# A change to a kernel

A Trainium2 kernel in raw Bass. Each change is traced through the code before it is run; then its result is given, and at the end why.

## The inputs

From the reference program:

~~~python
D_MODEL = 2048
BATCH = 1
SEQ = 128
DEPTH = 2
DEC_BATCH = 1
DEC_SEQ = 128
PAST_LEN = 128
GRID_W = 64
N_MIXERS = 2
N_HEADS = 16
HEAD_DIM = D_MODEL // N_HEADS
NA_ROWS_MAX = 8
NA_COLS = 16
RPB_R = 2 * NA_ROWS_MAX - 1
RPB_C = 2 * NA_COLS - 1
S5_CH = 16
S5_GROUPS = D_MODEL // S5_CH
S5_P = 64
Q_BLOCK = 128
EPS = 1e-6
DT_MIN = 0.001
DT_MAX = 0.1
kernel_name = "hybrid_na_s5_prefix_denoise_step"
_drawn_inputs = setup_inputs
def setup_inputs(seed: int = 0) -> dict:
    key = jax.random.key(seed)
    ks = jax.random.split(key, 32)
    f32 = jnp.float32
    d = D_MODEL
    sd = d ** -0.5
    def nrm(k, shape, s=1.0):
        return jax.random.normal(k, shape, f32) * s
    n_idx = jnp.arange(S5_P, dtype=f32)
    return {
        "x_prompt": nrm(ks[0], (BATCH, SEQ, d)),
        "x_sample": nrm(ks[1], (DEC_BATCH, DEC_SEQ, d)),
        "cache_l0_k": nrm(ks[2], (DEC_BATCH, PAST_LEN, N_HEADS, HEAD_DIM)),
        "cache_l0_v": nrm(ks[3], (DEC_BATCH, PAST_LEN, N_HEADS, HEAD_DIM)),
        "state_l1_s5": nrm(ks[4], (DEC_BATCH, 2, 2, S5_GROUPS, S5_P), 0.5),
        "c": nrm(ks[5], (DEC_BATCH, d)),
        "c_ctx": nrm(ks[6], (d,)),
        "l0_norm_g": 1.0 + nrm(ks[7], (d,), 0.1),
        "l0_w_ada": nrm(ks[8], (d, 3 * d), 0.5 * sd),
        "l0_b_ada": nrm(ks[9], (3 * d,), 0.01),
        "l0_w_in": nrm(ks[10], (d, 4 * d), sd),
        "l0_rpb": nrm(ks[11], (N_HEADS, RPB_R, RPB_C), 0.1),
        "l0_w_out": nrm(ks[12], (d, d), sd),
        "l1_norm_g": 1.0 + nrm(ks[13], (d,), 0.1),
        "l1_w_ada": nrm(ks[14], (d, 3 * d), 0.5 * sd),
        "l1_b_ada": nrm(ks[15], (3 * d,), 0.01),
        "l1_w_in": nrm(ks[16], (d, 2 * d), sd),
        "l1_a_re": -0.5 + nrm(ks[17], (2, S5_GROUPS, S5_P), 0.01),
        "l1_a_im": jnp.pi * n_idx + nrm(ks[18], (2, S5_GROUPS, S5_P), 0.01),
        "l1_log_dt": jax.random.uniform(ks[19], (2, S5_GROUPS), f32,
                                        minval=math.log(DT_MIN), maxval=math.log(DT_MAX)),
        "l1_b_re": nrm(ks[20], (2, S5_GROUPS, S5_P, S5_CH), (2.0 * S5_CH) ** -0.5),
        "l1_b_im": nrm(ks[21], (2, S5_GROUPS, S5_P, S5_CH), (2.0 * S5_CH) ** -0.5),
        "l1_c_re": nrm(ks[22], (2, S5_GROUPS, S5_CH, S5_P), (2.0 * S5_P) ** -0.5),
        "l1_c_im": nrm(ks[23], (2, S5_GROUPS, S5_CH, S5_P), (2.0 * S5_P) ** -0.5),
        "l1_d": nrm(ks[24], (d,)),
        "l1_w_glu": nrm(ks[25], (d, d), sd),
        "l1_b_glu": nrm(ks[26], (d,), 0.01),
        "l1_w_out": nrm(ks[27], (d, d), sd),
        "final_norm_g": 1.0 + nrm(ks[28], (d,), 0.1),
    }
def setup_inputs(seed=0):
    import zlib
    import numpy as np
    out = dict(_drawn_inputs(seed))
    spreads = {}
    factors = {'cache_l0_k': 2.937,
     'l0_b_ada': 4.257,
     'l0_rpb': 64.0,
     'l1_b_ada': 3.047,
     'l1_a_re': 20.615,
     'l1_b_glu': 64.0,
     'l1_c_re': 3.219,
     'l1_c_im': 3.234}
    for name, (base, spread) in spreads.items():
        noise = np.random.default_rng([zlib.crc32(name.encode()), seed]).standard_normal(out[name].shape)
        drawn = base * np.exp(spread * noise) if base else spread * noise
        out[name] = __import__('jax').numpy.asarray(drawn.astype(out[name].dtype))
    for name, factor in factors.items():
        out[name] = (out[name] * factor).astype(out[name].dtype)
    return out
~~~

## The kernel

This version passes the check below. Parts that the changes do not touch are left out, as marked.

~~~python
import math
from contextlib import ExitStack
import concourse.bass as bass
from concourse import mybir
import numpy as np
F32 = mybir.dt.float32
F32R = mybir.dt.float32r
ALU = mybir.AluOpType
ACT = mybir.ActivationFunctionType
AX = mybir.AxisListType.X
P = 128
D = 2048
KT = D // P
NS = 2
BN = 512
CK = 4
NCK = KT // CK
# ... lines 18 to 21 left out
GRID_W, NA_COLS, NA_ROWS = 64, 16, 8
NEG = -1e30
S5G, S5P, S5C = 128, 64, 16
CH = 4
NCH = P // CH
# ... lines 27 to 33 left out
B_IN0, B_OUT0, B_IN1, B_GLU, B_OUT1, B_END = 0, 16, 20, 28, 32, 36
EARLY = 8
E_SLOTS = 6
N_EARLY = EARLY * NCK
T_IN0 = 3
UB = 2 * NCK
NU = B_END * UB
AHEAD = 3
TG = KT // 2
STAGES = (B_IN0, B_OUT0, B_IN1, B_GLU, B_OUT1)
def table_units(n):
# ... lines 45 to 50 left out
    return tuple(UB * B_OUT0 + u for u in steps)
# ... lines 52 to 56 left out
def ada_beside(b):
    return T_IN0 <= b < 15 or B_OUT0 <= b < B_OUT0 + 4
GATE0, SHIFT1, SCALE1, GATE1 = range(4)
FIN_B = (7, 11, 15, B_IN1)
B_TURNS = B_GLU
ORDER_AT = tuple(UB * (B_IN1 + 1 + w) + 4 for w in range(NW))
# ... lines 63 to 86 left out
Y_AT = tuple(x + (4, 4, 3, 4)[w] for w, x in enumerate(HY_AT))
X_AT = ((), tuple(UB * B_OUT0 + u for u in (-4, -2, -1, 1, 1, 2, 3, 4)),
        tuple(UB * B_IN1 + u for u in (0, 0, 0, 1, 2, 3, 4, 5)),
# ... lines 90 to 108 left out
def pairs_at(g):
    return tuple(p for p in range(N_EARLY // 2) if (g == 0 or 2 * g - 3.2 <= pair_unit(p) - 0.25) and pair_unit(p) - 0.25 < 2 * g - 1.2)
def table_bank(n, half):
    return 5 if n < 2 else 5 + half
def c_slot(n):
    return (n % 2, n // 2 + 1) if n < 8 else (n % 4, n // 4 + (3 if n % 4 < 2 else -1))
def s5_at(starts, n, k):
    return next(((w, k - x) for w, x in enumerate(starts) if 0 <= k - x < n), None)
def quarters_at(starts, k):
    return [(w, q) for w, x in enumerate(starts) for q in range(4) if x + (q // 2 if w == NW - 1 else q) == k]
def outputs_at(k):
    return [(w, k - x) for w, x in enumerate(Y_AT) if 0 <= k - x < 4]
def ahead(k):
    return [(i, g) for i, units in enumerate(X_AT) for g, x in enumerate(units) if x == k]
# ... lines 123 to 130 left out
    return next((hb for hb in range(4) if k == (32 * hb + ATT_HB[i] if hb else ATT_0[i])), None)
def splits_at(k):
    last = UB * (B_END - 1)
    if k < 29:
        return {21: (22,), 22: (23, 24), 23: (25,), 24: (26, 27), 25: (28,), 26: (29, 30), 27: (31,), 28: (32,)}.get(k, ())
    if k < last - 2:
        return (k + 4,)
    return {last - 2: (last + 2, last + 3), last - 1: (last + 4, last + 5), last: (last + 6, last + 7)}.get(k, ())
def acc_bank(b):
# ... lines 140 to 145 stand in the diff
    return sum(x <= b for x in FIN_B)
def ada_order(b):
    return sum(ada_beside(x) for x in range(b))
def build(nc, d):
    with ExitStack() as ctx:
        K = 1024
        def at(name, shape, off, dt=F32):
            return nc.alloc_sbuf_tensor_at(name, shape, dt, offset=16512 + off)
        def sem(name):
            return ctx.enter_context(nc.semaphore(name))
        raw = at("raw", [P, 4, CK * BN], 0)
# ... lines 157 to 162 stand in the diff
        X = at("X", [P, NS, D], 112 * K)
        gate = at("gate", [P, NS, D], 128 * K)
        WA = at("WA", [P, NS, D], 144 * K)
        m = 160 * K
        const = at("const", [P, 2 * P + 2 * KT], m)
        ident = const[:, 0:P]
        bT = const[:, P:P + 96].rearrange("p (a i) -> p a i", i=4)
        gT = const[:, P + 96:2 * P].rearrange("p (l k) -> p l k", k=KT)
        condT = const[:, 2 * P:].rearrange("p (k s) -> p k s", s=NS)
        coef = at("coef", [P, NW, 2, 2, 2 * GW], m + 2 * K)
        shT = at("shT", [P, 2, KT, NS], m + 6 * K + 768)
        gsT = at("gsT", [P, 2, KT, NS], m + 7 * K + 256)
        stat = at("stat", [P, 32], m + 7 * K + 640)
        modt = at("modt", [P, 64], m + 7 * K + 768)
        cT32 = at("cT32", [P, KT, 32], m + 8 * K)
# ... lines 178 to 181 left out
        early = [at(f"early{i}", [P, CK * BN], x) for i, x in enumerate((112 * K, 120 * K, ar, ar + 8 * K))]
# ... lines 183 to 207 left out
        ctab = [at(f"ctab{i}", [P, 2, CH, GQ, S5C], x) for i, x in enumerate((64 * K, 68 * K, ar, ar + 4 * K))]
# ... lines 209 to 213 left out
        hy = [at(f"hy{i}", [P, 2, 8, NCH, NS], x) for i, x in enumerate((ar + 16 * K, ar + 20 * K, ar + 24 * K, m + 8 * K))]
# ... lines 215 to 220 left out
        Y = at("Y", [P, NS, D], 48 * K)
# ... lines 222 to 224 left out
        ps = ctx.enter_context(nc.psum_tensor("ps", [P, 8, BN], F32))
        band_d = nc.dram_tensor("band_scratch", (NW, 4, 4, 2, S5C, NDL * S5C), F32).ap()
        bt_d = nc.dram_tensor("btab_scratch", (NW, P, NR * 2 * P), F32).ap()
        ct_d = nc.dram_tensor("ctab_scratch", (NW, P, 4, 2 * CH * GQ * S5C), F32).ap()
        u_d = nc.dram_tensor("u_scratch", (NS * P, D), F32).ap()
        x_keep = nc.dram_tensor("x_keep", (P, NS * D), F32).ap()
        gate_d = nc.dram_tensor("gate_rows", (2, NS * D), F32).ap()
        y_d = nc.dram_tensor("y_scratch", (NS * P, D), F32).ap()
        s_const, s_pole, s_x = sem("const_in"), sem("poles_in"), sem("x_in")
# ... lines 234 to 246 stand in the diff
        s_ang, s_exp, s_pow = sem("s5_angles"), sem("s5_exp"), sem("s5_powers")
        s_pwb, s_pwc = sem("b_powers"), sem("c_powers")
        s_btm, s_btT, s_bs = sem("b_table"), sem("b_tr"), sem("b_staged")
        s_bsout = [sem(f"b_stored{i}") for i in range(2)]
        s_ctm, s_ends, s_bbm = sem("c_table"), sem("c_ends"), sem("bb_ready")
        s_ctout, s_dm, s_f = sem("c_stored"), sem("skip_in"), sem("s5_factors")
        s_band, s_bandsb, s_bandd, s_bandout = sem("band_pe"), sem("band_sb"), sem("band_d"), sem("band_stored")
        s_attin, s_kvout = sem("att_in"), sem("kv_out")
        s_qT, s_qTsb, s_kT, s_kTsb = sem("qT_pe"), sem("qT_sb"), sem("kT_pe"), sem("kT_sb")
        s_sc, s_sub, s_prob = sem("scores"), sem("scores_shifted"), sem("probs")
        s_pT, s_pTsb, s_pv, s_og = sem("pT_pe"), sem("pT_sb"), sem("pv"), sem("gated_o")
# ... lines 258 to 276 left out
        def entering(w, q):
            xs = slice(16 * q, 16 * q + 16)
            first = h0[:, w, :, xs].rearrange("p i (x s) -> p i x s", s=NS)
            src = sb[:, w % 2, 0:NCH - 1, :, xs].rearrange("p k i (x s) -> p i x k s", s=NS)
            return hy[q], first, src
        def wait_evacuated(eng, b):
            if b < B_OUT0:
                eng.wait_ge(s_evA, NS * (b + 1))
            elif b < B_IN1:
                eng.wait_ge(s_evV, NS * (b - B_OUT0 + 1))
            elif b < B_GLU:
                eng.wait_ge(s_evA, NS * (B_OUT0 + b - B_IN1 + 1))
            else:
                eng.wait_ge(s_evV, NS * (B_IN1 - B_OUT0 + b - B_GLU + 1))
# ... lines 291 to 296 stand in the diff
        def chain(eng, s):
            n = [0]
            def mark(ins):
                n[0] += 1
                ins.then_inc(s, 1)
                eng.wait_ge(s, n[0])
            return mark
        @block.sync
        def _(sp):
            for st in range(NS):
                sp.dma_start(WA[:, st], d["x"][st]).then_inc(s_x, 16)
            def b_table_quarter(n):
                if n == 0:
                    for half in range(2):
                        sp.wait_ge(s_bsout[half], 16 * NQ)
                    sp.wait_ge(s_ctout, 16 * NQ)
                    sp.wait_ge(s_bandout, 128 * NW)
                if n >= 4:
                    sp.wait_ge(s_S, n - 3)
                sp.dma_start(btab[:, n % 4].rearrange("p r i c -> p (r i c)"),
                             bt_d[n // 4, :, n % 4 * 4 * 2 * P:(n % 4 + 1) * 4 * 2 * P]).then_inc(s_bt[n % 4], 16)
            def store_u(w):
                for st in range(NS):
                    sp.wait_ge(s_evA, NS * (B_OUT0 + w) + st + 1)
                    sp.dma_start(u_d[st * P:(st + 1) * P, w * BN:(w + 1) * BN], ub[w % 2][:, st]).then_inc(s_ubout[w % 2], 16)
            def load_u(w):
                sp.wait_ge(s_ubout[w % 2], 32 * (w // 2 + 1))
                if w == 0:
                    sp.wait_ge(s_adaout, GATE1 + 1)
                else:
                    sp.wait_ge(s_u2p, 2 * w)
                for gh in range(2):
                    for st in range(NS):
                        src = u_d[st * P:(st + 1) * P, w * BN:(w + 1) * BN]
                        sp.dma_start(u2[gh * M2 + st:(gh + 1) * M2:NS],
                                     src.rearrange("(k t) (e g c) -> k t e g c", t=CH, e=2, g=2)[:, :, :, gh]).then_inc(s_u2, 16)
            for g in range(B_END * NCK):
# ... lines 334 to 336 left out
                for e in [2 * p + i for p in pairs_at(g) for i in range(2)]:
                    if e >= E_SLOTS:
                        sp.wait_ge(s_ada0, e - E_SLOTS + 1)
                    dst, landed = early_slot(e)
                    sp.dma_start(dst, d["wada"][e // NCK, :, e % NCK]).then_inc(landed, 16)
                if g >= 4:
                    sp.wait_ge(s_wused, 2 * (g - 3))
                slot = w_slot(g)[0]
                sp.dma_start(raw[:, slot], d["w"][g]).then_inc(s_raw[slot], 16)
                for w in range(NW):
                    if g == NCK * (B_IN1 + w + 1) + 3:
# ... lines 348 to 362 stand in the diff
            sp.dma_start(d["y"][1, :, 0:2 * BN], X[:, 1, 0:2 * BN]).then_inc(s_out, 16)
            sp.wait_ge(s_out, 48)
        @block.gpsimd
        def _(pool):
            seq = chain(pool, s_pool)
            for name, dst in (("ldt", tmp[:, 0]), ("are", tmp[:, 1]), ("aim", tmp[:, 2])):
                pool.dma_start(dst, d[name]).then_inc(s_pole, 16)
            pool.dma_start(dm[:], d["dm"][0]).then_inc(s_dm, 16)
# ... lines 371 to 386 left out
            def quarter(n):
                w = n // 4
                if n >= 1 and n % 4 == 0:
                    store_bands(w - 1)
                    pool.dma_start(dm[:], d["dm"][w]).then_inc(s_dm, 16)
                pool.wait_ge(s_bbm, n + 1)
                if n >= 1:
                    pool.wait_ge(s_band, n)
                    pool.wait_ge(s_ctout, 16 * n)
                seq(nc.gpsimd.tensor_copy(bbf[fwd], bb[fwd]))
                seq(nc.gpsimd.tensor_copy(bbb[bwd], bb[bwd]))
# ... lines 398 to 403 stand in the diff
                    last = nc.gpsimd.tensor_scalar(ce[:, 1, j], par[:, 3], -1.0, None, ALU.mult)
                    if j == 0:
                        seq(last)
                last.then_inc(s_ends, 1)
                pool.wait_ge(s_ends, n + 1)
                pool.wait_ge(s_ctm, 2 * (n + 1))
                pool.dma_start(ct_d[w, :, n % 4].rearrange("p (i x) -> p i x", i=2),
                               ce[:, :, 1:CH + 1].rearrange("p i t g c -> p i (t g c)")).then_inc(s_ctout, 16)
# ... lines 412 to 428 left out
            def gate_load(lay):
                pool.dma_start(gate[:].rearrange("p s c -> p (s c)"), gate_d[lay].partition_broadcast(P)).then_inc(s_gatein, 16)
            def attention_inputs(hb):
                for name, dst in (("bias", bias_b), ("kcT", kc_b), ("vc", vc_b)):
                    pool.dma_start(dst[:], d[name][hb]).then_inc(s_attin, 16)
            gate_bias(0)
            b_inputs(0)
            c_inputs(0)
            for hb in range(NH // HB):
                if hb >= 1:
# ... lines 439 to 455 stand in the diff
            pool.wait_ge(s_kvout, 16 * 8)
            for st in range(NS):
                pool.dma_start(X[:, st], d["x"][st]).then_inc(s_x2in, 16)
            quarter(12)
            for i in range(1, 4):
                quarter(12 + i)
            store_bands(NW - 1)
            for half in range(2):
                pool.wait_ge(s_bsout[half], 16 * NQ)
            for w in range(NW):
                for src, dst, ri, sign in ((0, 0, 0, 1.0), (0, 1, 1, 1.0), (1, 0, 1, -1.0), (1, 1, 0, 1.0)):
                    o = coef[:, w, dst, src].rearrange("p (x s) -> p x s", s=NS)
                    power = apw[:, ri, CH, w * GW:(w + 1) * GW].unsqueeze(2).to_broadcast([P, GW, NS])
                    last = nc.gpsimd.tensor_scalar(o, power, sign, None, ALU.mult)
                    if (w, src, dst) != (NW - 1, 1, 1):
# ... lines 471 to 496 left out
            def entering_backward(w):
# ... lines 498 to 500 left out
                for q in range(4):
# ... lines 502 to 506 left out
                    pool.wait_ge(s_wused, HY_AT[w] + q + 1)
                    dst, first, src = entering(w, q)
                    nc.gpsimd.tensor_copy(dst[S5P:P, :, :, NCH - 1], first[S5P:P])
                    nc.gpsimd.tensor_copy(dst[S5P:P, :, :, 0:NCH - 1], src[S5P:P, :, :, ::-1]).then_inc(s_hyb, 1)
# ... lines 511 to 540 left out
            gate_load(1)
# ... lines 542 to 549 left out
        def _(pe):
            mm = nc.tensor.matmul
            tr = nc.tensor.transpose
            def ada_tile(kt, rhs):
                for j in range(4):
                    last = mm(ps[32 * j:32 * j + 32, 4], cT32[:, kt], rhs[:, j * BN:(j + 1) * BN],
                              start=kt == 0, stop=kt == KT - 1)
                return last
            pe.wait_ge(s_cond, 1)
            def ada_early(p):
                for e in (2 * p, 2 * p + 1):
                    c = e // NCK
                    if e % NCK == 0 and c >= 1:
                        pe.wait_ge(s_adasb, c)
                        pe.wait_ge(s_adaEout, c)
                    src, landed = early_slot(e)
                    pe.wait_ge(landed, 16 * (e // E_SLOTS + 1))
                    for i in range(CK):
                        kt = e % NCK * CK + i
                        for j in range(4):
                            c0 = i * BN + j * P
                            last = mm(ps[32 * j:32 * j + 32, 4, 0:P], cT32[:, kt], src[:, c0:c0 + P],
                                      start=kt == 0, stop=kt == KT - 1)
                    last.then_inc(s_ada0, 1)
# ... lines 574 to 578 left out
            def tables(k):
                for n in range(NQ):
                    units = table_units(n)
                    for half in range(2):
                        if k == transposed_at(n)[half]:
                            if half == 0:
# ... lines 585 to 589 left out
                                if n >= 3:
                                    pe.wait_ge(s_og, 2 * min(n // 3, 4))
# ... lines 592 to 597 left out
                            if n < 2:
                                pe.wait_ge(s_xlo, (k + 2) // T_IN0 + 1)
                                if half == 1:
                                    pe.wait_ge(s_bs, 2 * n + 1)
                            for r in range(2):
                                for ri in range(2):
                                    c0 = (2 * r + ri) * P
                                    src = bt[:, ri, 4 * half + 2 * r:4 * half + 2 * r + 2].rearrange("p e c -> p (e c)")
                                    last = tr(ps[:, table_bank(n, half), c0:c0 + P], src, ident[:])
                            last.then_inc(s_btT, 1)
                    if k == units[3]:
# ... lines 609 to 615 left out
                        for half in range(2):
                            for ri in range(2):
                                for j in range(4):
                                    lhs = (bbf, bbb)[half][:, ri, 2 * j:2 * j + 2].rearrange("p e c -> p (e c)")
                                    j0 = (0, 2)[half]
                                    rhs = ce[:, ri, j0:j0 + CH].rearrange("p s (j e) c -> p e s j c", e=2)[:, :, :, j]
                                    out = ps[32 * j:32 * j + 32, table_bank(n, 0), half * P:(half + 1) * P]
# ... lines 623 to 625 left out
            def transposed(i, g):
                n = TG * i + g
                src = (WA, WA, WA, Y, WA)[i]
                if i == 0:
                    pe.wait_ge(s_xn, g // 2 + 1)
                if i == 1:
                    pe.wait_ge(s_og, 2 * (g // 2 + 1) if g < 4 else 8)
# ... lines 633 to 652 left out
                for k in range(2):
                    for st in range(NS):
                        last = tr(ps[:, x_bank(n), (2 * k + st) * P:(2 * k + st + 1) * P],
                                  src[:, st, (2 * g + k) * P:(2 * g + k + 1) * P], ident[:])
                last.then_inc(s_tp, 1)
            def unit(k0, b, u):
# ... lines 659 to 662 left out
                elif u == 0 and b >= T_IN0:
                    wait_evacuated(pe, b - 3 if b in (T_IN0, T_IN0 + 1, B_TURNS + 3, B_TURNS + 4) else b - 2)
                pe.wait_ge(s_lo, k0 + 1)
                if u == UB - 1 and (B_OUT0 <= b < B_IN1 or b >= B_OUT1):
# ... lines 667 to 670 left out
                last.then_inc(s_wused, 1)
            def products(k0, b, u, streams):
                hi, slot = whi_at(k0), w_slot(k0 // 2)[0]
                for k in range(2):
                    kt = 2 * u + k
                    for st in streams:
                        acc = ps[:, acc_bank(b) + st]
                        mm(acc, xhi[:, kt, st], hi[:, k], start=kt == 0, stop=False)
                        mm(acc, xhi[:, kt, st], wlo[:, slot, k0 % 2, k], start=False, stop=False)
                        last = mm(acc, xlo[:, kt, st], hi[:, k], start=False, stop=kt == KT - 1)
# ... lines 681 to 689 left out
            def q_or_k(src, dst_bank, s):
                for st in range(NS):
                    for h in range(HB):
                        last = tr(ps[:, dst_bank + st, h * P:(h + 1) * P], src[:, st, h * P:(h + 1) * P], ident[:])
                last.then_inc(s, 1)
            def attention(k, b):
                hb = attention_at(k, "q")
                if hb is not None:
# ... lines 698 to 700 left out
                    if hb >= 1:
                        pe.wait_ge(s_og, 2 * hb)
# ... lines 703 to 749 left out
                        last = mm(ps[:, 6, c], pT[:, 2, c], vc_b[:, c], start=False, stop=True)
                    last.then_inc(s_pv, 1)
            def modulation(b, u):
                if b in (FIN_B[SHIFT1], FIN_B[SCALE1]) and u == 3:
                    pe.wait_ge(s_adasb, EARLY + fins(b) - 1)
                    pe.wait_ge(s_sub, 3 * (b // 4 + 1))
                    for i in range(4):
# ... lines 757 to 763 stand in the diff
                        if n == KT * SHIFT1:
# ... lines 765 to 772 stand in the diff
                    pe.wait_ge(s_adaout, fins(B_END))
                else:
                    pe.wait_ge(s_uTsb, 2 * w)
                for i in range(2):
                    for v in range(4):
                        last = tr(ps[:, 5 + i, v * P:(v + 1) * P], u2p[:, 4 * i + v], ident[:])
                    last.then_inc(s_uT, 1)
            def s5_sums(w, q):
# ... lines 781 to 786 left out
                for ri in range(2):
                    for k in range(4):
                        for e in range(2):
                            h = slice(e * M2, (e + 1) * M2)
                            c0 = (4 * ri + k) * M2
                            last = mm(ps[:, (4, 7)[e], c0:c0 + M2], btab[h, q, k, ri],
# ... lines 793 to 835 left out
            for k in range(NU - UB):
                b, u = place(k)
                if u == 0 and b == B_IN1:
# ... lines 839 to 842 left out
                for p in range(2, N_EARLY // 2):
# ... lines 844 to 855 left out
        def _(act):
            af = nc.scalar.activation
# ... lines 858 to 860 left out
            af(cT32[:, :, 0:NS], condT[:], ACT.Silu).then_inc(s_cond, 1)
            def square_sums(src, c, junk, before, added=None):
                for st in range(NS):
# ... lines 864 to 867 left out
                    af(junk(st), src[:, st, c * BN:(c + 1) * BN], ACT.Square,
# ... lines 869 to 871 left out
            def junk_wa(st):
                return WA[:, st, 0:BN]
            def root(i):
                act.wait_ge(s_rstd, 2 * i + 1)
                af(stat[:, 8 * i + 4:8 * i + 6], stat[:, 8 * i + 2:8 * i + 4], ACT.Sqrt).then_inc(s_stat, 1)
                act.wait_ge(s_rstd, 2 * i + 2)
            def scale_rows(i, src, dst, blocks):
                for c in blocks:
                    cols = slice(c * BN, (c + 1) * BN)
                    for st in range(NS):
                        last = af(dst[:, st, cols], src[:, st, cols], ACT.Copy, scale=stat[:, 8 * i + 6 + st:8 * i + 7 + st])
                    last.then_inc(s_xn, 1)
            def poles():
                act.wait_ge(s_pole, 16 * 3)
                af(tmp[:, 3], tmp[:, 0], ACT.Exp).then_inc(s_exp, 1)
            def pole_angles():
                act.wait_ge(s_ang, 1)
                af(tmp[:, 5], tmp[:, 4], ACT.Exp)
                af(tmp[:, 9], tmp[:, 8], ACT.Sin)
                af(tmp[:, 10], tmp[:, 8], ACT.Sin, scale=0.5).then_inc(s_mag, 1)
            def adasb_early(c):
                act.wait_ge(s_ada0, NCK * (c + 1))
                if c >= 2:
                    act.wait_ge(s_adaE, c - 1)
                af(adasb[:, c % 2, 0:P], ps[:, 4, 0:P], ACT.Copy).then_inc(s_adasb, 1)
            def tables(k):
                for n in range(NQ):
                    units = table_units(n)
                    for half in range(2):
                        if k == transposed_at(n)[half]:
                            if n >= 1:
                                act.wait_ge(s_bsout[half], 16 * n)
                            act.wait_ge(s_btT, 2 * n + half + 1)
                            af(bs[:, half].rearrange("p x c -> p (x c)"), ps[:, table_bank(n, half)], ACT.Copy).then_inc(s_bs, 1)
                            c0 = (n % 4 * 2 + half) * BN
                            act.wait_ge(s_bs, 2 * n + half + 1)
                            act.dma_start(bt_d[n // 4, :, c0:c0 + BN], bs[:, half].rearrange("p x c -> p (x c)")).then_inc(s_bsout[half], 16)
                    if k == units[3]:
# ... lines 910 to 913 left out
                        af(bands[:, n % 4, :, CH - 1:NDL], bank[:, 0:P].rearrange("p (e k c) -> p e k c", e=2, c=S5C), ACT.Copy)
                        af(bands[:, n % 4, :, 0:CH - 1], bank[:, P:2 * P].rearrange("p (e k c) -> p e k c", e=2, c=S5C)[
                            :, :, 0:CH - 1], ACT.Copy).then_inc(s_bandsb, 1)
            act.wait_ge(s_x, 32)
            for c in range(NCK):
                square_sums(WA, c, junk_bank, NS * c)
            act.wait_ge(s_stat, 8)
            root(0)
            scale_rows(0, WA, WA, (0,))
            poles()
            def split(k):
                g = k // 2
                slot, loads = w_slot(g)
                act.wait_ge(s_raw[slot], 16 * loads)
                last = NU - UB
                if 4 <= k < last:
                    act.wait_ge(s_wused, k - 3)
                if k >= last + 4:
                    act.wait_ge(s_wused, k - 7)
                src = raw[:, slot, (k % 2) * 2 * BN:(k % 2 + 1) * 2 * BN]
                af(whi_at(k).rearrange("p k c -> p (k c)"), src, ACT.Copy).then_inc(s_hi, 1)
            def high(i, g):
# ... lines 936 to 940 left out
                elif i in (0, 2):
# ... lines 942 to 945 left out
                    for k in range(2):
                        for st in range(NS):
                            kt = 2 * g + k
                            x = ps[:, x_bank(n), (2 * k + st) * P:(2 * k + st + 1) * P]
                            last = af(x, x, ACT.Identity, bias=shT[:, i // 2, kt, st:st + 1],
# ... lines 951 to 953 left out
                af(xhi[:, 2 * g:2 * g + 2].rearrange("p k s c -> p (k s c)"), ps[:, x_bank(n)], ACT.Copy).then_inc(s_xhi, 1)
            def evacuate_in0(b):
                hb, j = b // 4, b % 4
                if hb >= 1:
                    if j == 0:
                        act.wait_ge(s_qT, hb)
                    elif j == 1:
                        act.wait_ge(s_kT, hb)
                        act.wait_ge(s_kvout, 32 * hb)
                    elif j == 2:
                        act.wait_ge(s_pv, hb)
                        act.wait_ge(s_kvout, 32 * hb)
                    else:
                        act.wait_ge(s_og, 2 * hb)
                for st in range(NS):
                    af(qkvz[:, j, st], ps[:, acc_bank(b) + st], ACT.Silu if j == 3 else ACT.Copy).then_inc(s_evA, 1)
            def attention(k):
                hb = attention_at(k, "q")
                if hb is not None:
# ... lines 973 to 976 left out
                    for st in range(NS):
                        af(qT[:, st], ps[:, (5 if hb else 4) + st], ACT.Copy, scale=QSCALE).then_inc(s_qTsb, 1)
                hb = attention_at(k, "k")
                if hb is not None:
                    act.wait_ge(s_kT, hb + 1)
                    for st in range(NS):
                        af(kT[:, st], ps[:, 5 + st], ACT.Copy).then_inc(s_kTsb, 1)
                hb = attention_at(k, "exp")
                if hb is not None:
                    for i in range(3):
                        act.wait_ge(s_sub, 3 * hb + i + 1)
                        af(pr[:, i], pr[:, i], ACT.Exp).then_inc(s_prob, 1)
                hb = attention_at(k, "pT")
                if hb is not None:
# ... lines 991 to 993 left out
                    for i in range(3):
                        af(pT[:, i], ps[:, 5 + i], ACT.Copy).then_inc(s_pTsb, 1)
            def s5_ordered(w):
# ... lines 997 to 1001 left out
                for e in range(2):
                    dst = u2p[:].rearrange("p v (e t c) -> p v e t c", e=2, t=CH)[:, :, e]
                    af(dst, u2[:, :, e].rearrange("p t (v c) -> p v t c", c=S5C), ACT.Copy).then_inc(s_u2p, 1)
            def s5_transposed(w, i):
                act.wait_ge(s_uT, 2 * w + i + 1)
                dst = utf[:, w].rearrange("p (g v) m -> p v g m", g=2)[:, 4 * i:4 * i + 4]
                af(dst, ps[:, 5 + i].rearrange("p (v g m) -> p v g m", v=4, g=2), ACT.Copy).then_inc(s_uTsb, 1)
            def s5_sums(w, q):
# ... lines 1010 to 1019 left out
                for e in range(2):
                    bank = ps[:, (4, 7)[e]].rearrange("p (i r k s) -> p i r k s", i=2, r=4, s=NS)
                    dst = sb[:, w % 2, :, :, 16 * q:16 * q + 16].rearrange("p k i (r e s) -> p i r e k s", e=2, s=NS)[:, :, :, e]
                    nc.scalar.copy(dst[0:S5P], bank[0:S5P]).then_inc(s_Ssb, 1)
                    nc.scalar.copy(dst[S5P:P], bank[S5P:P, :, :, ::-1]).then_inc(s_Ssb, 1)
            def s5_entering(w, q):
# ... lines 1026 to 1032 left out
                dst, first, src = entering(w, q)
                fwd, bwd = dst[0:S5P], dst[S5P:P]
                af(fwd[:, :, :, 0], first[0:S5P], ACT.Copy)
                if w == NW - 1:
                    af(bwd[:, :, :, NCH - 1], first[S5P:P], ACT.Copy)
                    nc.scalar.copy(bwd[:, :, :, 0:NCH - 1], src[S5P:P, :, :, ::-1])
                nc.scalar.copy(fwd[:, :, :, 1:NCH], src[0:S5P]).then_inc(s_hy, 1)
            def s5_outputs(w, q):
# ... lines 1041 to 1045 left out
                dst = ys[:, :, 64 * q:64 * q + 64].rearrange("p t (r c) -> p t r c", r=4)
                af(dst, bank.rearrange("p (r t c) -> p t r c", r=4, t=CH), ACT.Gelu_apprx_tanh).then_inc(s_ysb, 1)
                if q == 3:
                    act.wait_ge(s_ysb, n + 1)
                    for e in range(2):
                        c0 = w * BN + e * 256
                        for st in range(NS):
                            act.dma_start(y_d[st * P:(st + 1) * P, c0:c0 + 256].rearrange("(k t) c -> k t c", t=CH),
                                          ys[e * M2 + st:(e + 1) * M2:NS]).then_inc(s_yout, 16)
            def s5_beside(k):
# ... lines 1056 to 1066 left out
                if k == Y_AT[NW - 1] + 4:
                    act.wait_ge(s_fsT, 1)
                    act.wait_ge(s_y, 4 * NW)
                    af(fso[:].rearrange("p i c -> p (i c)"), ps[:, 6, 0:2 * P], ACT.Copy).then_inc(s_fso, 1)
            adasb_early(0)
            split(0)
            high(0, 0)
            pole_angles()
            scale_rows(0, WA, WA, (1,))
            for k in range(NU):
# ... lines 1077 to 1080 left out
                if k >= T_IN0 * (EARLY - 1) and k != UB * B_IN1 - 1:
                    for x in splits_at(k):
                        split(x)
                if u == 0 and b in (FIN_B[SHIFT1], FIN_B[SCALE1]):
                    act.wait_ge(s_ada1, KT * fins(b))
                    if b == FIN_B[SCALE1]:
                        act.wait_ge(s_adafin, 1)
                    af(adasb[:, 0], ps[:, 4], ACT.Copy).then_inc(s_adasb, 1)
                if k < T_IN0 * (EARLY - 1) and k % T_IN0 == 0:
                    split(k + 1)
                if eighth_at(k):
                    adasb_early(eighth_at(k))
                    split(k + 1)
                    high(0, eighth_at(k))
                    split(k + 2)
                if k in (5, 11):
                    scale_rows(0, WA, WA, (k // 6 + 2,))
# ... lines 1098 to 1100 left out
                if u == UB - 1:
                    if b < B_GLU and not B_OUT0 <= b < B_IN1:
                        act.wait_ge(s_wused, k + 1)
                    if b < B_OUT0:
                        evacuate_in0(b)
                    if B_IN1 <= b < B_IN1 + NW:
                        w = b - B_IN1
                        if w >= 2:
                            act.wait_ge(s_ubout[w % 2], 32 * (w // 2))
                        for st in range(NS):
                            af(ub[w % 2][:, st], ps[:, acc_bank(b) + st], ACT.Copy).then_inc(s_evA, 1)
                    if b == B_IN1 + NW:
                        for i in range(2):
                            act.wait_ge(s_ubout[i], 32 * NW // 2)
# ... lines 1115 to 1121 stand in the diff
                            af(unused[:], ident[:, 0:1], ACT.Sqrt)
                        square_sums(X, b % 4, junk_wa, 9 * (1 + n // 4) + NS * (n % 4), n)
                    if b == B_IN1 - 1:
                        act.wait_ge(s_stat, 17)
                        root(1)
                        scale_rows(1, X, WA, (1, 3))
                    if B_GLU <= b < B_OUT1:
                        for st in range(NS):
                            n = NS * (b - B_GLU) + st
                            act.wait_ge(s_evV, NS * (B_IN1 - B_OUT0) + n + 1)
                            if n >= 2:
                                act.wait_ge(s_g, n - 1)
                            af(tg[:, 2 + st], tg[:, st], ACT.Sigmoid).then_inc(s_gsig, 1)
                    if k + 1 == UB * B_IN1:
                        for g in range(AHEAD):
                            high(STAGES.index(B_IN1), g)
                        split(k + 4)
            af(unused[:], ident[:, 0:1], ACT.Sqrt)
            c = NCK - 1
            for st in range(NS):
                act.wait_ge(s_x2, NS * 7 + st + 1)
                act.wait_ge(s_stat, 24 + 2 * st)
                af(junk_wa(st), X[:, st, c * BN:(c + 1) * BN], ACT.Square,
                   accum_out=stat[:, 24 + NS * c + st:25 + NS * c + st]).then_inc(s_stat, 1)
                act.wait_ge(s_rstd, 5 + 2 * st)
                af(stat[:, 20 + st:21 + st], stat[:, 18 + st:19 + st], ACT.Sqrt).then_inc(s_stat, 1)
            act.wait_ge(s_rstd, 8)
            act.wait_ge(s_xg, NCK + 1)
            af(X[:, 1, c * BN:(c + 1) * BN], Y[:, 1, c * BN:(c + 1) * BN], ACT.Copy, scale=stat[:, 23:24]).then_inc(s_finA, 1)
# ... lines 1151 to 1154 left out
        def _(dve):
# ... lines 1156 to 1211 left out
            def b_bar(n):
# ... lines 1213 to 1225 left out
                tt(bb[:, 1], bb[:, 1], m2g, ALU.add).then_inc(s_bbm, 1)
                dve.wait_ge(s_bbm, n + 1)
            def b_table(n, ri):
                def times(dst, power, v):
                    return tt(dst.rearrange("p (g t c) -> p g t c", t=CH, c=S5C),
# ... lines 1231 to 1237 left out
            def c_table(n, ri):
# ... lines 1239 to 1244 left out
                def times(dst, power, v):
                    return tt(dst.rearrange("p (t g c) -> p t g c", t=CH, c=S5C),
# ... lines 1247 to 1287 left out
            def split(k):
                g = k // 2
                slot = w_slot(g)[0]
                dve.wait_ge(s_hi, k + 1)
                src = raw[:, slot, (k % 2) * 2 * BN:(k % 2 + 1) * 2 * BN]
                tt(wlo[:, slot, k % 2].rearrange("p k c -> p (k c)"), src,
                   whi_at(k).rearrange("p k c -> p (k c)").bitcast(F32), ALU.subtract).then_inc(s_lo, 1)
# ... lines 1295 to 1313 left out
            def attention(k):
# ... lines 1315 to 1337 left out
                if hb is not None:
                    dve.wait_ge(s_pv, hb + 1)
                    if hb >= 1:
                        dve.wait_ge(s_og, 2 * hb)
# ... lines 1342 to 1345 left out
                if hb is not None:
                    for st in range(NS):
                        dve.wait_ge(s_evA, NS * (4 * hb + 3) + st + 1)
                        tt(WA[:, st, hb * BN:(hb + 1) * BN], tmo[:, st], qkvz[:, 3, st], ALU.mult).then_inc(s_og, 1)
            def modulation(b, u):
                if u == 1 and b in (FIN_B[GATE0], FIN_B[GATE1]):
                    lay = (FIN_B[GATE0], FIN_B[GATE1]).index(b)
                    dve.wait_ge(s_ada1, KT * fins(b))
                    dve.wait_ge(s_bg, 16 * (lay + 1))
                    tt(bgate[:], ps[:, 4], bgate[:], ALU.add).then_inc(s_adaout, 1)
                if u == 4 and b in (FIN_B[SHIFT1], FIN_B[SCALE1]):
# ... lines 1357 to 1363 left out
                    else:
                        t = modt[:, 0:KT * NS]
                        seq(tt(t.rearrange("p (j i s) -> p j i s", i=4, s=NS), val, bias, ALU.add))
                        gain = gT[:, 1].unsqueeze(2).to_broadcast([P, KT, NS])
                        nc.vector.scalar_tensor_tensor(gsT[:, 1], t.rearrange("p (k s) -> p k s", s=NS), 1.0, gain,
                                                       ALU.add, ALU.mult).then_inc(s_adaout, 1)
            def residual(b, lay, buf):
                c0 = b % 4 * BN
                dve.wait_ge(s_gatein, 16 * (lay + 1))
                for st in range(NS):
                    if st == 0:
                        dve.wait_ge(s_first, 4 * lay + b % 4 + 1)
                    else:
                        dve.wait_ge(s_wused, UB * (b + 1))
                    tt(buf[:, st], ps[:, acc_bank(b) + st], gate[:, st, c0:c0 + BN], ALU.mult).then_inc(s_evV, 1)
                    dve.wait_ge(s_evV, NS * (b - B_OUT0 if b < B_IN1 else 8 + b - B_OUT1) + st + 1)
                    tt(X[:, st, c0:c0 + BN], X[:, st, c0:c0 + BN], buf[:, st], ALU.add).then_inc(s_x2, 1)
                dve.wait_ge(s_x2, NS * (b % 4 + 1 + 4 * lay))
            def scan(*steps):
# ... lines 1383 to 1389 left out
                if len(steps) == 2 and min(k for w, k in steps) > 0:
# ... lines 1391 to 1397 left out
                    for half in range(2):
                        seq(tt(nxt, nxt, t12[:, :, :, half], ALU.add))
# ... lines 1400 to 1407 left out
                for half in range(2):
                    for nxt, t in chains:
                        last = tt(nxt, nxt, t[:, :, half], ALU.add)
# ... lines 1411 to 1428 left out
            split(0)
            low(0, 0)
            for k in range(NU):
# ... lines 1432 to 1437 left out
                        modulated(i, g)
                    low(i, g)
                if k >= T_IN0 * (EARLY - 1) and k != UB * B_IN1 - 1:
                    for x in splits_at(k):
                        split(x)
                modulation(b, u)
                if k in YZ_AT:
# ... lines 1445 to 1450 stand in the diff
                    dve.wait_ge(s_yz, w + 1)
                if k < T_IN0 * (EARLY - 1) and k % T_IN0 == 0:
                    split(k + 1)
# ... lines 1454 to 1462 stand in the diff
                    first_power()
                    power(1, 1)
                if k == 2:
                    power(2, 1)
                    power(2, 2)
                    factors()
                attention(k)
                tables(k)
                if u == UB - 1:
                    if B_OUT0 <= b < B_IN1:
                        if b == B_OUT0:
                            dve.wait_ge(s_x2in, 32)
                        residual(b, 0, pr)
                    if b == B_IN1 - 1:
                        mean_squares(1)
                        dve.wait_ge(s_rstd, 4)
                        for c in (0, 2):
                            cols = slice(c * BN, (c + 1) * BN)
                            for st in range(NS):
                                last = ts(WA[:, st, cols], X[:, st, cols], stat[:, 14 + st:15 + st], None, ALU.mult)
                            last.then_inc(s_xnv, 1)
                    if B_GLU <= b < B_OUT1:
                        c0 = (b - B_GLU) * BN
                        dve.wait_ge(s_wused, k + 1)
                        dve.wait_ge(s_vec, 32)
                        for st in range(NS):
                            n = NS * (b - B_GLU) + st
                            if n >= 2:
                                dve.wait_ge(s_gsig, n - 1)
                            tt(tg[:, st], ps[:, acc_bank(b) + st], bglu[:, c0:c0 + BN], ALU.add).then_inc(s_evV, 1)
                        for st in range(NS):
                            n = NS * (b - B_GLU) + st
                            dve.wait_ge(s_gsig, n + 1)
                            g_ = WA[:, st, c0:c0 + BN]
# ... lines 1497 to 1505 left out
                    if k + 1 == UB * B_IN1:
                        i = STAGES.index(B_IN1)
# ... lines 1508 to 1511 left out
                        split(k + 4)
            cols = slice((NCK - 1) * BN, NCK * BN)
            for st in range(NS):
                dve.wait_ge(s_last, st + 1)
                tt(tg[:, st], ps[:, acc_bank(B_END - 1) + st], gate[:, st, cols], ALU.mult).then_inc(s_evV, 1)
# ... lines 1517 to 1527 left out
                dve.wait_ge(s_xg, NCK + st)
# ... lines 1529 to 1540 left out
def _lay_out(i):
# ... lines 1542 to 1544 left out
    order = [place(k) for k in range(NU)]
    w = w[[b for b, u in order], [u for b, u in order]].reshape(NU // 2, 2, P, 2 * BN).transpose(0, 2, 1, 3)
    early = i["l0_w_ada"][:, :2 * D].reshape(NCK, CK, P, 2, EARLY, 2 * P).transpose(4, 2, 0, 1, 3, 5)
    const = [np.eye(P, dtype=f), np.stack([i["l0_b_ada"], i["l1_b_ada"]]).reshape(96, P).T,
             np.stack([i["l0_norm_g"], i["l1_norm_g"]]).reshape(2 * KT, P).T,
             np.stack([i["c_ctx"], i["c"][0]]).reshape(NS, KT, P).transpose(2, 1, 0).reshape(P, KT * NS)]
    out = {
        "x": np.stack([i["x_prompt"][0], i["x_sample"][0]]),
        "w": w.reshape(NU // 2, P, CK * BN),
        "wada": early.reshape(EARLY, P, NCK, CK * BN),
        "const": np.concatenate(const, axis=1),
        "wadag": np.stack([a.reshape(KT, P, D).transpose(1, 0, 2) for a in (
            i["l0_w_ada"][:, 2 * D:], *np.split(i["l1_w_ada"], 3, axis=1))]),
# ... lines 1558 to 1573 left out
    c0 = np.clip(q % GRID_W - NA_COLS // 2, 0, GRID_W - NA_COLS)
    ok = (k % GRID_W >= c0) & (k % GRID_W < c0 + NA_COLS)
# ... lines 1576 to 1583 left out
    st = i["state_l1_s5"][0].reshape(2, 2, NW, 2, NR, S5P)
# ... lines 1585 to 1602 left out
~~~

## The check

Each version is built for the chip and then run in the instruction-level simulator with its race detector on. The run must end, and the outputs must be finite and agree with the reference within bounds. A version can fail by a data race, a semaphore race, a deadlock, NaN or inf, wrong values, a read of memory that it has not written, or a refusal by the build. The simulator fills memory that was never written with NaN and refuses most reads of bytes that still belong to an earlier tile.

## Change 1, to the kernel above

~~~diff
--- before.py
+++ after.py
@@ -140,6 +140,7 @@
     if b < T_IN0:
         return (0, 2, 6)[b]
     return 4 if b == B_TURNS + 2 else 2 * ((b + 1 + (b > B_TURNS + 2)) % 2)
+N_LATER, N_FOUR = 4 * KT, 3 * KT
 def x_bank(n):
     return X_BANK[n // TG][n % TG]
 def fins(b):
@@ -157,6 +158,8 @@
         whi = at("whi", [P, 4, 2, BN], 32 * K, F32R)
         wlo = at("wlo", [P, 4, 2, 2, BN], 0, F32R)
         araw = at("araw", [P, 2, CK * BN], 64 * K)
+        araw_m = at("araw_m", [P, 2, CK * BN], 128 * K)
+        araw_l = [at(f"araw_l{i}", [P, CK * BN], x) for i, x in enumerate((176 * K, 188 * K))]
         whi_l = at("whi_l", [P, 4, 2, BN], 64 * K, F32R)
         xhi = at("xhi", [P, KT, NS, P], 80 * K, F32R)
         xlo = at("xlo", [P, KT, NS, P], 96 * K, F32R)
@@ -234,13 +237,14 @@
         s_early = [sem(f"early_in{i}") for i in range(4)]
         s_parb, s_parc = sem("b_params_in"), sem("c_params_in")
         s_raw = [sem(f"raw_in{i}") for i in range(4)]
-        s_araw = [sem(f"araw_in{i}") for i in range(2)]
+        s_araw = [sem(f"araw_in{i}") for i in range(4)]
         s_hi, s_lo, s_wused = sem("w_hi"), sem("w_lo"), sem("w_used")
         s_ada0, s_ada1 = sem("ada_early_used"), sem("ada_used")
         s_cz, s_cond, s_adasb = sem("cond_zero"), sem("cond_ready"), sem("ada_sb")
         s_adaE, s_adaEout = sem("ada_early_fin"), sem("ada_early_out")
         s_adafin, s_adaout, s_bg = sem("ada_fin"), sem("ada_out"), sem("bgate_in")
         s_growout, s_gatein = sem("gate_rows_stored"), sem("gate_in")
+        s_silu = sem("z_silu")
         s_evA, s_evV = sem("acc_evacuated_act"), sem("acc_evacuated_dve")
         s_tp, s_taff, s_xhi, s_xlo = sem("t_pe"), sem("t_affine"), sem("x_hi"), sem("x_lo")
         s_dve, s_pool = sem("dve_order"), sem("pool_order")
@@ -291,6 +295,15 @@
         def whi_at(k):
             first = UB * (B_END - 1)
             return whi_l[:, k - first] if first <= k < first + 4 else whi[:, k % 4]
+        def later_slot(n):
+            early_loads = (N_EARLY + E_SLOTS - 1) // E_SLOTS
+            if n < N_FOUR and n % 4 >= 2:
+                return araw_m[:, n % 2], s_araw[n % 4], n // 4 + 1
+            if n < N_FOUR:
+                return araw[:, n % 2], s_araw[n % 2], early_loads + n // 4 + 1
+            if n >= N_LATER - 2:
+                return araw_l[n % 2][:], s_araw[2 + n % 2], N_FOUR // 4 + 1
+            return araw[:, n % 2], s_araw[n % 2], early_loads + N_FOUR // 4 + (n - N_FOUR) // 2 + 1
         def early_slot(e):
             i = e % E_SLOTS
             return (araw[:, i], s_araw[i]) if i < 2 else (early[i - 2][:], s_early[i - 2])
@@ -348,15 +361,22 @@
                         store_u(w)
                     if g == NCK * (B_IN1 + w + 1) + 4:
                         load_u(w)
-                b, half = (g // NCK - 1, 1) if g % NCK == 1 else (g // NCK, 0)
-                if g % 2 == 1 and ada_beside(b):
+                b, half = (g // NCK, 0) if g % NCK == 3 else (g // NCK - 1, 1)
+                if g % NCK in (3, 0 if b < B_OUT0 else 1) and ada_beside(b):
                     for c in (2 * half, 2 * half + 1):
                         n = NCK * ada_order(b) + c
-                        if n >= 2:
+                        dst, landed, _ = later_slot(n)
+                        if n >= N_LATER - 2:
+                            sp.wait_ge(s_og, 8)
+                        elif n >= N_FOUR + 2:
                             sp.wait_ge(s_ada1, n - 1)
+                        elif n >= 4:
+                            sp.wait_ge(s_ada1, n - 3)
+                        elif n >= 2:
+                            sp.wait_ge(s_bbm, 1)
                         else:
                             sp.wait_ge(s_ada0, N_EARLY - 1 + n)
-                        sp.dma_start(araw[:, n % 2], d["wadag"][n // KT, :, n % KT]).then_inc(s_araw[n % 2], 16)
+                        sp.dma_start(dst, d["wadag"][n // KT, :, n % KT]).then_inc(landed, 16)
             sp.wait_ge(s_fin, 1)
             sp.dma_start(d["y"][0], X[:, 0]).then_inc(s_out, 16)
             sp.wait_ge(s_fin, 2)
@@ -398,6 +418,9 @@
                 if n + 1 < NQ:
                     pool.wait_ge(s_btm, 2 * (n + 1))
                     b_inputs(n + 1)
+                if n == 1:
+                    pool.wait_ge(s_ada0, N_EARLY)
+                    attention_inputs(0)
                 pool.wait_ge(s_parc, 16 * (n + 1))
                 for j in (0, CH + 1):
                     seq(nc.gpsimd.tensor_copy(ce[:, 0, j], par[:, 2]))
@@ -439,17 +462,16 @@
                     pool.wait_ge(s_pv, hb)
                     attention_inputs(hb)
                 quarter(3 * hb)
-                if hb == 0:
-                    pool.wait_ge(s_wused, 20)
-                    attention_inputs(hb)
                 if hb == 2:
                     gate_rows(0)
                     gate_bias(1)
-                    gate_load(0)
                 quarter(3 * hb + 1)
                 pool.wait_ge(s_evA, NS * (4 * hb + 2))
                 pool.dma_start(d["new_k"][:, hb * BN:(hb + 1) * BN], qkvz[:, 1, 0]).then_inc(s_kvout, 16)
                 quarter(3 * hb + 2)
+                if hb == 3:
+                    pool.wait_ge(s_ada1, N_FOUR)
+                    gate_load(0)
                 pool.wait_ge(s_evA, NS * (4 * hb + 3))
                 pool.dma_start(d["new_v"][:, hb * BN:(hb + 1) * BN], qkvz[:, 2, 0]).then_inc(s_kvout, 16)
             pool.wait_ge(s_og, 8)
@@ -757,7 +779,7 @@
                         last = tr(ps[:, 7, i * P:(i + 1) * P], adasb[:, 0, i * P:(i + 1) * P], ident[:])
                     last.then_inc(s_adafin, 1)
                 if ada_beside(b) and u % 4 == 3:
-                    for c in (u // 2 - 1, u // 2):
+                    for c in (u // 2 - 1, u // 2) if B_OUT0 <= b < B_IN1 - 1 else range(4 * (u // 7)):
                         n = NCK * ada_order(b) + c
                         if n == 0:
                             pe.wait_ge(s_qTsb, 2)
@@ -765,8 +787,9 @@
                             pe.wait_ge(s_adaout, GATE0 + 1)
                         elif n in (KT * SCALE1, KT * GATE1):
                             pe.wait_ge(s_adasb, EARLY + n // KT - 1)
-                        pe.wait_ge(s_araw[n % 2], 16 * ((N_EARLY + E_SLOTS - 1) // E_SLOTS + n // 2 + 1))
-                        ada_tile(n % KT, araw[:, n % 2]).then_inc(s_ada1, 1)
+                        src, landed, count = later_slot(n)
+                        pe.wait_ge(landed, 16 * count)
+                        ada_tile(n % KT, src).then_inc(s_ada1, 1)
             def s5_transposed(w):
                 pe.wait_ge(s_u2p, 2 * (w + 1))
                 if w == 0:
@@ -1115,7 +1138,13 @@
                     if B_IN1 + NW <= b < B_GLU:
                         c0 = (b - B_IN1 - NW) * BN
                         for st in range(NS):
-                            af(WA[:, st, c0:c0 + BN], ps[:, acc_bank(b) + st], ACT.Silu).then_inc(s_evA, 1)
+                            func = ACT.Silu if b == B_GLU - 1 else ACT.Copy
+                            af(WA[:, st, c0:c0 + BN], ps[:, acc_bank(b) + st], func).then_inc(s_evA, 1)
+                    if b == B_GLU - 1:
+                        wait_evacuated(act, B_GLU - 2)
+                        for st in range(NS):
+                            z = WA[:, st, 0:c0]
+                            af(z, z, ACT.Silu).then_inc(s_silu, 1)
                     if B_OUT0 <= b < B_IN1 or B_OUT1 <= b < B_END - 1:
                         n = b - B_OUT0 if b < B_IN1 else 4 + b - B_OUT1
                         if b % 4 == 3:
@@ -1445,6 +1474,7 @@
                     w = YZ_AT.index(k)
                     if w == 0:
                         wait_evacuated(dve, B_GLU - 1)
+                        dve.wait_ge(s_silu, NS)
                     dve.wait_ge(s_yin[w], 16)
                     cols = slice(w * BN, (w + 1) * BN)
                     tt(WA[:, :, cols], WA[:, :, cols], Y[:, :, cols], ALU.mult).then_inc(s_yz, 1)
@@ -1454,9 +1484,9 @@
                 if eighth_at(k):
                     c = eighth_at(k)
                     early_columns(c)
+                    split(k + 1)
                     if c % 2 == 0:
                         modulated(0, c)
-                    split(k + 1)
                     low(0, c)
                     split(k + 2)
                 if k == 0:
~~~

### Trace

1. The hunks in order.
- Constants: N_LATER = 64, N_FOUR = 48.
- Buffers: `araw_m` at 128K (16 KiB, the bytes of `gate`); `araw_l` at 176K and 188K (8 KiB each).
- Semaphores: `s_araw` grows from 2 to 4; `s_silu` is new.
- `later_slot(n)` gives buffer, semaphore and count.
- SP: new trigger steps g, new reuse waits, new destination for `wadag`.
- Pool: `attention_inputs(0)` moves into `quarter(1)` behind `s_ada0 >= 32`; `gate_load(0)` moves to hb 3 behind `s_ada1 >= 48`.
- PE: the ada tiles are grouped differently over units and read `later_slot`.
- ACT: blocks 24 to 26 are evacuated by Copy and later get an in-place Silu on `WA`; DVE waits for `s_silu`.
- DVE: `split(k + 1)` moves before `modulated(0, c)`.

2. Are the trigger steps complete? `ada_beside` holds for b = 3..14 and 16..19, giving n = 0..47 and 48..63. g%4 == 3 gives (g//4, half 0). For b < 16, g = 4(b+1) gives half 1; for b >= 16, g = 4(b+1)+1 does. b = 3: g = 15 loads n = 0,1 and g = 16 loads n = 2,3. b = 14: g = 59 and 60 load 44..47. g = 64 and 65 give b = 15, which is not beside. g = 68 gives b = 16 with the tuple (3, 1), so nothing; g = 69 loads 50,51. b = 19: g = 79 loads 60,61 and g = 81 loads 62,63. g = 0 gives b = -1, not beside. Each n is loaded once, in order.

3. Are the PE groups complete? The conditional expression takes `(u // 2 - 1, u // 2)` only for b = 16, 17, 18: u = 3 gives 0,1 and u = 7 gives 2,3. Otherwise `range(4 * (u // 7))` is empty at u = 3 and 0..3 at u = 7. Each n is used once, in order, K tiles 0..15 per accumulation.

4. Do the counts match? Early loads on `araw[:, 0]` are e = 0, 6, ..., 30 (six) and on `araw[:, 1]` e = 1, ..., 31 (six); `early_loads` = 37//6 = 6. n = 0 waits for load 7, n = 44 for 6+11+1 = 18, n = 48 for 6+12+0+1 = 19, n = 60 for 6+12+6+1 = 25. The loads on `s_araw[0]` after the early ones are 12 and then 7, so 25 agrees. `s_araw[2]` carries n = 2, 6, ..., 46 (12 loads) and then 62 as the 13th; `N_FOUR // 4 + 1` = 13. The odd side is the same.

5. Can a slot be overwritten before its tile is used, or two loads share a semaphore in flight? n = 0 waits `s_ada0 >= 31` (e = 30 used), n = 1 waits 32. n = 4..49 waits `s_ada1 >= n - 3`: n = 6 waits 3, so tile 2 is done; n = 48 waits 45, tile 44; n = 49 waits 46. n = 50 waits 49, tile 48. n = 60 waits 59, tile 58. n = 62 is behind SP's earlier wait `s_ada1 >= 60`, so tile 46 is long past on `s_araw[2]`. Each consumed tile had waited for its full count, so no increments mix. The Trainium skill's DMA page warns against two DMAs in flight on one semaphore; that case does not arise here.

6. Could SP and PE wait on each other? At g = 4b+4 SP waits `s_wused >= 8b+2`, then at most `s_ada1 >= 4o` with o = `ada_order(b)`: the previous block's tiles, issued by PE around unit 8b-1. PE needs this load at unit 8b+7. For b = 16, g = 69 waits `s_wused >= 132` and `s_ada1 >= 49, 50`, from unit 131; PE needs them at 135. g = 79 waits for 59 and 60 from unit 151. g = 81 waits for 156 and `s_og >= 8`; PE needs them at 159. No `store_u` lies before (the first is at g = 87). For n = 2, `s_bbm >= 1` comes from DVE's first `b_bar`; the tables of n < 2 sit beside the early units (`s_xlo` thresholds (k+2)//3+1 with eight x eighths, so k up to about 21), before unit 31. This closes.

7. Bank 4. Tile 0 moves from unit 27 to 31, still behind `s_qTsb >= 2`. Tile 16 (b = 7, u = 7) waits for GATE0's `s_adaout`, which DVE makes at u = 1 from `s_ada1 >= 16`: blocks 3..6 give 16. b = 11 needs 32 and b = 15 needs 48, both complete. b = 20 needs 64, complete at unit 159. Tiles 32 and 48 keep their `s_adasb` waits. Accumulation starts clear each quadrant as before.

8. Is `gate` free for `araw_m`? The last tile in it is n = 47, and `gate_load(0)` waits `s_ada1 >= 48`. The consumers of gate, blocks 16 on, wait for `s_gatein`. Does Pool deadlock there? `s_ada1` 48 comes at unit 119; the next Pool wait, `s_evA >= 30`, is for block 14, evacuated after that unit too, so it likely closes no cycle. `gate_load` reads `gate_d` later than before, with `gate_rows(0)` and `gate_bias(1)` still ahead. At the low end, n = 2 waits for `s_bbm >= 1`; what else lies in 128K..144K early is left out.

9. `araw_l`: the neighbours' addresses (`ar`, `qkvz`, `pr`) are left out. `s_og >= 8` covers the attention compute. Does anything cover the last K and V stores, if `qkvz` lies there? `s_wused >= 156` implies that PE passed `wait_evacuated` for block 16, whose residual waited `s_x2in`, which Pool issues after `s_kvout >= 128`. So those stores are ordered as well. The end address, 16512 + 196K, is below 224 KiB.

10. `attention_inputs(0)`: can Pool in `quarter(1)` wait for `s_ada0 >= 32` while PE waits for `s_ends` 2? `eighth_at` is served at k = 1, 4, ..., 19 by the split pattern, so all 32 early tiles are issued by about unit 19. In the passing order Pool waited for `s_wused >= 20` before starting `quarter(1)`, so PE's bands for n = 1 must lie at k >= 19 already. No cycle. The early slots that may lie under these buffers are all consumed at `s_ada0` 32; other tenants are left out.

11. Silu. Block 27 runs `wait_evacuated(act, 26)`: `s_evA >= 2*(16+26-20+1)` = 46, so the copied columns 0:1536 are complete before ACT reads them; c0 = 3*512. Block 27 writes 1536:2048, disjoint, with Silu directly. Does DVE's product read before the Silu? At w = 0 it waits for `s_evA >= 48` and `s_silu >= 2`; w = 1..3 follow on the same engine. ACT waits for nothing from DVE in between. In-place Silu SBUF to SBUF is legal on ACT, and silu of a copied fp32 value equals silu of the PSUM value.

12. `split(k + 1)` on DVE before `modulated`: it waits for `s_hi >= k+2`. ACT does `adasb_early(c)`, `split(k + 1)`, and only then `high(0, c)`, which may need the modulated data. ACT's split needs `s_wused >= k-2` and raw data, neither dependent on this `modulated`. No cycle, and `low` still follows `modulated`.

13. Every count, slot and order that can be formed closes. The riskiest new access is the load of n = 2, 3 into the gate bytes, closed at its start by `sp.wait_ge(s_bbm, 1)` as far as printed and at its end by `pool.wait_ge(s_ada1, N_FOUR)`. The remaining doubt is a tenant at an unprinted address, which would show as a data race. The forecast is a pass.

Verdict before the run: it passes the check (chance of passing: 77 in 100).

### Result

The version passed the check. It also gave the right result on a Trainium2 chip.

## Why change 1 passed

A near version failed with a data race:

~~~text
RaceCondition: Single-core race (core 0)
WRITE(bias_b_81) without proper synchronization with prior op WRITE(early3_75) that updates early_in3 to 80, but this WRITE only waited on early_in3 >= 64. Both are SDMA packets (numbered per (queue, engine) ring, over the whole run, in the order their producers registered them): prior is packets on HWDGE queue of SP (qSPDynamicHW) engines 0,1,2,3,4,5,6,7,8,9,10,11,12,13,14,15 (#41 on engine 0); current is packets on SWDGE queue 0 (qPoolDynamic) engines 0,1,2,3,4,5,6,7,8,9,10,11,12,13,14,15 (#11 on engine 0): different DMA queues, and nothing but a waited semaphore orders packets across queues [cut]
[cut]
~~~

From that version to this one:

~~~diff
--- before.py
+++ after.py
@@ -420,4 +420,5 @@
                     b_inputs(n + 1)
                 if n == 1:
+                    pool.wait_ge(s_ada0, N_EARLY)
                     attention_inputs(0)
                 pool.wait_ge(s_parc, 16 * (n + 1))
~~~

The easiest place to break was the moved `attention_inputs(0)`. It now runs inside `quarter(1)`, and its DMA into `bias_b` lands on bytes that `early3` used. `pool.wait_ge(s_ada0, N_EARLY)` keeps that right.

Early slot 5 is `early[3]`, loaded for e = 5, 11, 17, 23 and 29. Those five loads take `early_in3` to 80. The near version lacks only this wait, and its message names exactly the last load: the write of `bias_b` was covered to `early_in3 >= 64`, not to 80. The two writes sit on different DMA queues, SP and Pool.

With the wait, PE has incremented `s_ada0` 32 times. For e = 29 it first ran `pe.wait_ge(landed, 16 * (e // E_SLOTS + 1))`, which is 80, and then read the tile. Pool therefore writes after both the landing and the last read. Before the change, `pool.wait_ge(s_wused, 20)` stood ahead of the same loads and likely gave the same order through PE's early products.

The deciding rule is in the message: nothing but a waited semaphore orders packets across queues. The Trainium skill's DMA page agrees: the completion semaphore is the ordering a kernel author has.

The trace in hindsight. Step 10 decided it: it ties `attention_inputs(0)` to `s_ada0 >= 32` and says the early slots are all consumed by then. Step 13 names the loads into the `gate` bytes as riskiest, while the near version's run shows that the Pool wait guards a real overlap.

Steps 8, 9 and 10 leaned on left-out lines: the early tenants of 128K to 144K, the neighbours of `araw_l`, and the unit pattern of `eighth_at`. The pass settles these doubts for the simulator's checks, and the message confirms the overlap of `early3` with `bias_b`.

To carry over. When a DMA load into reused bytes is moved earlier and its old wait is removed, check that the new wait covers the last load and last read of every previous tenant, slot by slot with counts, above all when the two loads are on different queues.
